# A change to a kernel

A Trainium2 kernel in Tile. Each change is traced through the code before it is run; then its result is given, and at the end why.

## The inputs

From the reference program:

~~~python
D_MODEL = 1024
BATCH = 1
SEQ = 1024
DEPTH = 2
N_META = 16
H_A = 4
QK_NOPE = 128
QK_ROPE = 64
V_DIM = 128
Q_LORA = 256
KV_LORA = 128
ROPE_THETA = 10000.0
Q_BLOCK = 128
H_B = 8
N_B = 64
RW = H_B * N_B
DECAY_LORA = 64
AAA_LORA = 64
GATE_LORA = 128
VRES_LORA = 32
RWKV_GN_EPS = 64e-5
MIX = H_A * V_DIM + RW
MLA_COLS = Q_LORA + KV_LORA + QK_ROPE
RWKV_COLS = 3 * RW + 2 * DECAY_LORA + 2 * AAA_LORA + GATE_LORA
IN_COLS = MLA_COLS + RWKV_COLS
N_GROUPS = 4
EXPERTS_PER_GROUP = 8
N_EXPERTS = N_GROUPS * EXPERTS_PER_GROUP
TOP_K = 2
E_HID = 256
MOE_BLOCK = 128
DN_ALPHA = (2 * DEPTH) ** 0.25
DN_BETA = (8 * DEPTH) ** -0.25
LN_EPS = 1e-5
RMS_EPS = 1e-6
kernel_name = 'hymba_mla_rwkv7_hmoe_deepnorm_encoder'
~~~

The reference program's inputs, by name, type and shape:

~~~text
x: float32 [1, 1024, 1024]
positions: int32 [1, 1024]
meta_tokens: float32 [16, 1024]
emb_ln_g: float32 [1024]
emb_ln_b: float32 [1024]
w_in: float32 [2, 1024, 2368]
mla_q_norm: float32 [2, 256]
mla_kv_norm: float32 [2, 128]
mla_w_uq: float32 [2, 256, 768]
mla_w_ukv: float32 [2, 128, 1024]
mla_out_norm: float32 [2, 512]
rwkv_mu_prev: float32 [2, 1920]
rwkv_mu_next: float32 [2, 1920]
rwkv_w0: float32 [2, 2, 512]
rwkv_w2: float32 [2, 2, 64, 512]
rwkv_a0: float32 [2, 2, 512]
rwkv_a2: float32 [2, 2, 64, 512]
rwkv_g2: float32 [2, 128, 512]
rwkv_k_k: float32 [2, 512]
rwkv_k_a: float32 [2, 512]
rwkv_r_k: float32 [2, 8, 64]
rwkv_gn_g: float32 [2, 512]
rwkv_gn_b: float32 [2, 512]
rwkv_v0: float32 [1, 512]
rwkv_v1: float32 [1, 512, 32]
rwkv_v2: float32 [1, 32, 512]
w_out: float32 [2, 1024, 1024]
ln1_g: float32 [2, 1024]
ln1_b: float32 [2, 1024]
moe_w_group: float32 [2, 1024, 4]
moe_b_group: float32 [2, 4]
moe_w_expert: float32 [2, 1024, 32]
moe_b_expert: float32 [2, 32]
moe_w1: float32 [2, 32, 1024, 256]
moe_w3: float32 [2, 32, 1024, 256]
moe_w2: float32 [2, 32, 256, 1024]
ln2_g: float32 [2, 1024]
ln2_b: float32 [2, 1024]
~~~

## The kernel

This version passes the check below. Parts that the changes do not touch are left out, as marked.

~~~python
import math
from contextlib import ExitStack
import numpy as np
import concourse.bass as bass
import concourse.tile as tile
from concourse import mybir
from concourse._compat import with_exitstack
F32 = mybir.dt.float32
F32R = mybir.dt.float32r
BF16 = mybir.dt.bfloat16
I32 = mybir.dt.int32
AF = mybir.ActivationFunctionType
# ... lines 13 to 16 left out
DEPTH, D, SEQ, META = 2, 1024, 1024, 16
L = SEQ + META
PAD = 48
AHEAD = 5
LP = L + PAD
NC = LP // 64
# ... lines 23 to 79 left out
def _layout(x):
    o = {"x": x["x"].reshape(SEQ, D), "positions": x["positions"].reshape(1, SEQ), "meta": x["meta_tokens"]}
    for n in ("emb_ln_g", "emb_ln_b"):
        o[n] = x[n].reshape(1, D)
# ... lines 84 to 95 left out
    def cols(a):
        return a.reshape(DEPTH, -1, 128).transpose(0, 2, 1)
    v0 = np.stack([np.zeros_like(x["rwkv_v0"][0]), x["rwkv_v0"][0]])
    o["cp"] = np.ascontiguousarray(np.concatenate(
        [cols(x["rwkv_mu_prev"]), cols(x["rwkv_mu_next"]), cols(x["rwkv_w0"].reshape(DEPTH, -1)),
         cols(x["rwkv_a0"].reshape(DEPTH, -1)), cols(x["rwkv_k_k"]), cols(x["rwkv_k_a"]),
         cols(x["rwkv_r_k"].reshape(DEPTH, -1)), cols(x["mla_q_norm"]), cols(x["mla_kv_norm"]),
         cols(x["mla_out_norm"]), cols(x["rwkv_gn_g"]), cols(x["rwkv_gn_b"]), cols(v0)], 2))
    o["w2"] = x["rwkv_w2"].reshape(DEPTH, 128, 512)
    o["a2"] = x["rwkv_a2"].reshape(DEPTH, 128, 512)
    o["g2"] = x["rwkv_g2"]
    o["v1"] = np.ascontiguousarray(x["rwkv_v1"][0].reshape(4, 128, 32).transpose(1, 0, 2))
    o["v2"] = x["rwkv_v2"][0]
    o["w_out"] = np.ascontiguousarray(x["w_out"].reshape(DEPTH, 8, 128, D).transpose(0, 2, 1, 3))
    wr = np.concatenate([x["moe_w_group"], x["moe_w_expert"]], -1)
    o["w_rt"] = np.ascontiguousarray(wr.reshape(DEPTH, 8, 128, 36).transpose(0, 2, 1, 3))
    o["b_rt"] = np.concatenate([x["moe_b_group"], x["moe_b_expert"]], -1)
    w13 = np.concatenate([x["moe_w1"], x["moe_w3"]], -1).reshape(DEPTH, NE, 8, 128, 512).transpose(0, 1, 3, 2, 4)
    w2 = x["moe_w2"].reshape(DEPTH, NE, 2, 128, D).transpose(0, 1, 3, 2, 4)
    o["w_moe"] = np.concatenate([w13.reshape(DEPTH, NE, 128, 4096), w2.reshape(DEPTH, NE, 128, 2048)], -1)
    o["consts"] = _consts()
    return {k: np.ascontiguousarray(v) for k, v in o.items()}
def pool(tc, **kw):
    return tc.tile_pool(reuse_waits="tile", **kw)
class Pair:
    def __init__(self, hi, lo):
        self.hi, self.lo = hi, lo
    def __getitem__(self, k):
        return Pair(self.hi[k], self.lo[k])
class Block:
    def __init__(self, banks):
        self.banks = list(banks)
    def __getitem__(self, k):
# ... lines 129 to 136 stand in the diff
    cc = const.tile([128, NCC], F32, name="cc")
    nc.sync.dma_start(cc, I["consts"])
    def K(name):
        o, w = CC[name]
        return cc[:, o:o + w]
    ident = K("ident")
    def small(name, v):
        t = const.tile([128, 1], F32, name=name)
        nc.gpsimd.memset(t, v)
        return t
    mhalf = small("mhalf", -0.5)
    eps_rms = small("eps_rms", 1e-6)
    eps_kk = small("eps_kk", 1e-12)
    def mm3(o, a, b, start=True, stop=True):
        nc.tensor.matmul(o, a.hi, b.hi, start=start, stop=False)
        nc.tensor.matmul(o, a.hi, b.lo, start=False, stop=False)
        nc.tensor.matmul(o, a.lo, b.hi, start=False, stop=stop)
    def pair(pool, shape, name, **kw):
        return Pair(pool.tile(shape, F32R, name=name + "_hi", **kw), pool.tile(shape, F32R, name=name + "_lo", **kw))
    def split(dst, src, e_hi=None, e_lo=None):
        e_hi = e_hi or nc.scalar
        e_lo = e_lo or nc.vector
        if e_hi is nc.scalar:
            nc.scalar.activation(dst.hi, src, AF.Copy)
        else:
            e_hi.tensor_copy(dst.hi, src)
        e_lo.tensor_tensor(dst.lo, src, dst.hi.bitcast(F32), op=OP.subtract)
    def bcast_row(pool, ap, n, name, **kw):
        t = pool.tile([128, n], F32, name=name, **kw)
        nc.sync.dma_start(t, bass.AP(tensor=ap.tensor, offset=ap.offset, ap=[[0, 128], [1, n]]))
        return t
    def layer_norm(wk, x, n, g, b, res, total):
        st = wk.tile([128, 4], F32, name="ln_st", bufs=3)
        nm, ss, rs = st[:n, 0:1], st[:n, 1:2], st[:n, 2:3]
        nc.vector.tensor_scalar(nm, total, -1.0 / D, None, op0=OP.mult)
        nc.scalar.activation(res[:n], x[:n], AF.Square, bias=nm, accum_out=ss)
        nc.vector.tensor_scalar(ss, ss, 1.0 / D, 1e-5, op0=OP.mult, op1=OP.add)
        nc.gpsimd.tensor_tensor(rs, ss, mhalf[:n], op=OP.pow)
        nc.vector.scalar_tensor_tensor(x[:n], x[:n], nm, g[:n], op0=OP.add, op1=OP.mult)
        nc.vector.scalar_tensor_tensor(res[:n], x[:n], rs, b[:n], op0=OP.mult, op1=OP.add)
    TILES = [(i, 128, META + 128 * i) for i in range(NT)] + [(NT, META, 0)]
    def row0(i):
        return 128 * i
    trig = const.tile([128, L], F32, name="trig")
    with pool(tc, name="rope", bufs=1) as rp:
        pi = rp.tile([128, SEQ], I32, name="pi")
        pos_ap = I["positions"]
        nc.sync.dma_start(pi, bass.AP(tensor=pos_ap.tensor, offset=pos_ap.offset, ap=[[0, 128], [1, SEQ]]))
        pf = rp.tile([128, L], F32, name="pf")
        nc.vector.tensor_copy(pf[:, :META], K("iota128")[:, :META])
        nc.vector.tensor_copy(pf[:, META:], pi)
        nc.vector.tensor_scalar(pf[:, META:], pf[:, META:], float(META), None, op0=OP.add)
        nc.vector.tensor_scalar(pf, pf, K("freq"), None, op0=OP.mult)
        kf = rp.tile([128, L], F32, name="kf")
        ki = rp.tile([128, L], I32, name="ki")
        nc.vector.tensor_scalar(ki, pf, 1.0 / (2 * math.pi), None, op0=OP.mult)
        nc.vector.tensor_copy(kf, ki)
        c1 = 6.28125
        c2 = float(np.uint32(np.float32(2 * math.pi - c1).view(np.uint32) & np.uint32(0xFFFFE000)).view(np.float32))
        c3 = 2 * math.pi - c1 - c2
        for c in (c1, c2, c3):
            nc.vector.scalar_tensor_tensor(pf, kf, -c, pf, op0=OP.mult, op1=OP.add)
        for lim, op, add in ((math.pi, OP.is_gt, -1.0), (-math.pi, OP.is_lt, 1.0)):
            nc.vector.tensor_scalar(kf, pf, lim, add, op0=op, op1=OP.mult)
            nc.vector.scalar_tensor_tensor(pf, kf, 2 * math.pi, pf, op0=OP.mult, op1=OP.add)
        nc.vector.tensor_scalar(pf, pf, math.pi, -math.pi, op0=OP.min, op1=OP.max)
        nc.scalar.activation(trig[:64], pf[:64], AF.Sin, scale=0.5)
        nc.scalar.activation(trig[64:], pf[64:], AF.Sin)
# ... lines 205 to 210 stand in the diff
    def transposed(pp, hT, ht, n, col):
        for q in range(2):
            ps = pp.tile([128, 4, 128], F32, name="tp", bufs=2)
            for c in range(4):
                nc.tensor.transpose(ps[:, c, :n], ht[:n, (4 * q + c) * 128:(4 * q + c + 1) * 128], ident[:n, :n])
            split(hT[:, 4 * q:4 * q + 4, col:col + n], ps[:, :, :n])
    def embed(hT, pp):
        with pool(tc, name="embw", bufs=2, side="right") as wk:
            g = bcast_row(wk, I["emb_ln_g"], D, "eg", bufs=1)
            b = bcast_row(wk, I["emb_ln_b"], D, "eb", bufs=1)
            for i, n, col in TILES[NT:] + TILES[:NT]:
                xt = wk.tile([128, D], F32, name="xt", bufs=3)
                nc.sync.dma_start(xt[:n], I["x"][128 * i:128 * i + n] if i < NT else I["meta"])
                ht = wk.tile([128, D], F32, name="ht", bufs=3)
                tot = wk.tile([128, 1], F32, name="tot", bufs=3)
                nc.scalar.activation(ht[:n], xt[:n], AF.Copy, accum_out=tot[:n])
                layer_norm(wk, xt, n, g, b, ht, tot[:n])
                nc.scalar.dma_start(h_rows[0][row0(i):row0(i) + n], ht[:n])
                transposed(pp, hT, ht, n, col)
    def rsqrt_rows(wk, rows, name, c, div, eps, n, dst):
        total = c * n
        q = max(x for x in range(1, 129) if total % x == 0)
        w = total // q
        d1 = dram.tile([c, n], F32, name=name + "_d1", tag="rows_d1", bufs=2)
        d2 = dram.tile([c, n], F32, name=name + "_d2", tag="rows_d2", bufs=2)
        nc.sync.dma_start(d1[:], rows)
        t = wk.tile([128, 2, 20], F32, name="rsq", bufs=2)
        flat = bass.AP(tensor=d1.tensor, offset=d1.offset, ap=[[w, q], [1, w]])
        nc.sync.dma_start(t[:q, 0, :w], flat)
        nc.vector.tensor_scalar(t[:q, 0, :w], t[:q, 0, :w], 1.0 / div, eps, op0=OP.mult, op1=OP.add)
        nc.gpsimd.tensor_tensor(t[:q, 1, :w], t[:q, 0, :w], mhalf[:q].to_broadcast([q, w]), op=OP.pow)
        nc.sync.dma_start(bass.AP(tensor=d2.tensor, offset=d2.offset, ap=[[w, q], [1, w]]), t[:q, 1, :w])
# ... lines 243 to 246 left out
    def combine(li, gates, hT, pp):
        with pool(tc, name="cbw", bufs=2, side="right") as wk:
            g = bcast_row(wk, I["ln2_g"][li], D, "l2g", bufs=1)
            b = bcast_row(wk, I["ln2_b"][li], D, "l2b", bufs=1)
            for i, n, col in ([] if li == DEPTH - 1 else TILES[NT:]) + TILES[:NT]:
                ys = wk.tile([128, 2, D], F32, name="ys", bufs=3)
                nc.sync.dma_start(ys[:n], y_rows[li][2 * 128 * i:2 * (128 * i + n)].rearrange("(p j) d -> p j d", j=2))
                x = wk.tile([128, D], F32, name="hc", bufs=3)
                nc.sync.dma_start(x[:n], h_rows[2 * li + 1][row0(i):row0(i) + n])
# ... lines 256 to 261 left out
                h2 = wk.tile([128, D], F32, name="h2", bufs=3)
                layer_norm(wk, x, n, g, b, h2, tot[:n])
                if li == DEPTH - 1:
                    nc.scalar.dma_start(out[128 * i:128 * i + n], h2[:n])
                else:
                    nc.scalar.dma_start(h_rows[2 * li + 2][row0(i):row0(i) + n], h2[:n])
                    transposed(pp, hT, h2, n, col)
    prev = None
    for li in range(DEPTH):
        last = li == DEPTH - 1
        cp = lay.tile([128, NCP], F32, name="cp")
        nc.sync.dma_start(cp, I["cp"][li])
        dcp = lay.tile([128, 15 + 4 + 16 + 4 + 4], F32, name="dcp")
        def P(name, j=0):
            return cp[:, CP[name] + j:CP[name] + j + 1]
        mu0 = dcp[:, 0:15]
        nc.vector.tensor_tensor(mu0, cp[:, CP["mup"]:CP["mup"] + 15], cp[:, CP["mun"]:CP["mun"] + 15], op=OP.add)
        nc.vector.tensor_scalar(mu0, mu0, -1.0, 1.0, op0=OP.mult, op1=OP.add)
        hka, omka = dcp[:, 39:43], dcp[:, 15:19]
        nc.vector.tensor_scalar(hka, cp[:, CP["ka"]:CP["ka"] + 4], 0.5, None, op0=OP.mult)
        nc.vector.tensor_scalar(omka, cp[:, CP["ka"]:CP["ka"] + 4], -0.5, 1.0, op0=OP.mult, op1=OP.add)
        hb = dcp[:, 19:35]
        nc.vector.tensor_scalar(hb, cp[:, CP["w0"]:CP["w0"] + 16], 0.5, None, op0=OP.mult)
        hv0 = dcp[:, 35:39]
        nc.vector.tensor_scalar(hv0, cp[:, CP["v0"]:CP["v0"] + 4], 0.5, None, op0=OP.mult)
        yatt_d = dram.tile([4, 128, L], F32, name="yatt_d", tag="yatt_d", bufs=2)
        lat_d = dram.tile([4, 128, L], F32, name="lat_d", tag="lat_d", bufs=2)
        v_dram = dram.tile([4, 128, L], F32, name="v_dram", tag="v_dram", bufs=2)
        vt_d = dram.tile([LP, 512], F32, name="vt_d", tag="vt_d", bufs=2)
        g_dram = dram.tile([4, 128, L], F32, name="g_dram", tag="g_dram", bufs=2)
        bw_d = dram.tile([4, 128, LP], F32, name="bw_d", tag="bw_d", bufs=2)
        bon_d = dram.tile([4, 128, LP], F32, name="bon_d", tag="bon_d", bufs=2)
        kr_d = dram.tile([2, 128, NC, 4, 128], F32, name="kr_d", tag="kr_d", bufs=2)
        bk_d = dram.tile([2, 128, NC, 4, 128], F32, name="bk_d", tag="bk_d", bufs=2)
        pc = lay.tile([128, 2, 4, NC], F32, name="pc")
        with pool(tc, name="ip", bufs=1, side="right") as ip, pool(tc, name="ipw", bufs=2, side="right") as wp, \
                pool(tc, name="ipj", bufs=5, space=PSUM) as pj, \
                pool(tc, name="ipq", bufs=1, space=PSUM) as pq, \
                pool(tc, name="ipp", bufs=2, space=PSUM) as pp, ExitStack() as late:
            hT = pair(ip, [128, 8, L], "hT")
            if li == 0:
# ... lines 303 to 308 stand in the diff
                return pp.tile([128, 512], F32, name="tp")
            def block():
                return Block(pj.tile([128, 512], F32, name="pj") for _ in CH)
            def chunks(ps):
                return [(ps[:, j, :n], slice(c0, c0 + n)) for j, (c0, n) in enumerate(CH)]
            def project(blk):
                wr = wp.tile([128, 8, 128], F32, name="w_raw")
                nc.sync.dma_start(wr, I["w_in"][li, blk])
                w = pair(wp, [128, 8, 128], "w")
                nc.gpsimd.tensor_scalar(w.hi, wr, 1.0, None, op0=OP.mult)
                nc.gpsimd.tensor_tensor(w.lo, wr, w.hi.bitcast(F32), op=OP.subtract)
                ps = block()
                for j, (c0, n) in enumerate(CH):
                    for kc in range(8):
                        mm3(ps[:, j, :n], w[:, kc], hT[:, kc, c0:c0 + n], start=kc == 0, stop=kc == 7)
                return ps
            def shifted(b, u):
                ps = project(4 + b)
                raw = wk.tile([128, L + 2], F32, name="praw")
                nc.gpsimd.memset(raw[:, 0:1], 0.0)
                nc.gpsimd.memset(raw[:, L + 1:L + 2], 0.0)
                for src, s in chunks(ps):
                    nc.scalar.activation(raw[:, 1:L + 1][:, s], src, AF.Copy)
                    nc.scalar.activation(u[:, s], src, AF.Copy, scale=mu0[:, b:b + 1])
                nc.vector.scalar_tensor_tensor(u, raw[:, 0:L], P("mup", b), u, op0=OP.mult, op1=OP.add)
                nc.vector.scalar_tensor_tensor(u, raw[:, 2:L + 2], P("mun", b), u, op0=OP.mult, op1=OP.add)
            def padded(name, bufs):
                t = wk.tile([128, LP], F32, name=name, bufs=bufs)
                nc.gpsimd.memset(t[:, :PAD], 0.0)
                return t
            def turned(a, v):
                vt = wk.tile([128, NT + 1, 128], F32, name="sq")
                for q0 in range(0, NT + 1, 4):
# ... lines 342 to 355 left out
            def key(i):
                k = padded("k", 2)
                shifted(4 + i, k[:, PAD:])
                sq = wk.tile([128, LP], F32, name="sq")
                nc.scalar.activation(sq, k, AF.Square, scale=P("kk", i))
                rows = wk.tile([2, LP], F32, name="rows")
                for c0, n in CHP:
                    ps = pq.tile([128, 512], F32, name="tq")
                    nc.tensor.matmul(ps[:2, :n], K("sel"), sq[:, c0:c0 + n], start=True, stop=True)
                    nc.scalar.activation(rows[:, c0:c0 + n], ps[:2, :n], AF.Copy)
                kk = wk.tile([128, LP], F32, name="kk", bufs=2)
                rsqrt_rows(wk, rows, "kk", 2, 1.0, 1e-12, LP, kk)
                nc.vector.scalar_tensor_tensor(kk, k, P("kk", i), kk, op0=OP.mult, op1=OP.mult)
                return k, kk
# ... lines 370 to 378 left out
            def row(i):
                r = padded("r", 2)
                shifted(i, r[:, PAD:])
                return r
            def elementwise(i, k, kk, r):
                for q0, n in ((0, 9), (9, 8)):
# ... lines 385 to 387 left out
                    for d in range(2):
# ... lines 389 to 394 left out
                        eN = wk.tile([128, n, 65], F32, name="eN", bufs=2)
# ... lines 396 to 402 left out
                        nc.gpsimd.tensor_scalar(pc[:, d, i, q0:q0 + n, None], eN[:, :, j:j + 1], 1.0, None, op0=OP.mult)
# ... lines 404 to 406 left out
                        nc.scalar.dma_start(kr_d[d, :, q0:q0 + n, i], KR.rearrange("p c a t -> p c (a t)"))
# ... lines 408 to 416 left out
                        nc.scalar.dma_start(bk_d[d, :, q0:q0 + n, i], BK.rearrange("p c a t -> p c (a t)"))
# ... lines 418 to 429 left out
            def gate():
# ... lines 431 to 435 left out
                nc.sync.dma_start(g2, I["g2"][li])
                for a in range(4):
                    gt = wk.tile([128, L], F32, name="praw")
# ... lines 439 to 443 left out
                    nc.scalar.dma_start(g_dram[a], gt)
# ... lines 445 to 447 left out
            def normed(name, lats, gains):
                rows = wk.tile([2, LP], F32, name="rows")[:1, :L]
                ps = block()
                for q, (blk, t) in enumerate(lats):
                    sq = wk.tile([128, LP], F32, name="sq")
                    nc.scalar.activation(sq[:, :L], t, AF.Square)
                    for j, (c0, n) in enumerate(CH):
                        nc.tensor.matmul(ps[:1, j, :n], K("ones")[:, 0:1], sq[:, c0:c0 + n], start=q == 0,
                                         stop=q == len(lats) - 1)
                for src, s in chunks(ps):
                    nc.scalar.activation(rows[:, s], src[:1], AF.Copy)
                rs = wk.tile([128, LP], F32, name="sq")[:, :L]
                rsqrt_rows(wk, rows, name, 1, 128.0 * len(lats), 1e-6, L, rs)
                for (blk, t), g in zip(lats, gains):
                    nc.vector.scalar_tensor_tensor(t, t, g, rs, op0=OP.mult, op1=OP.mult)
                    nc.scalar.dma_start(lat_d[blk], t)
            def latent(blk):
                ps = project(blk)
                t = wl.tile([128, L], F32, name="lat")
                if blk < 3:
                    stretch(t, ps)
                else:
                    for src, s in chunks(ps):
                        nc.vector.tensor_tensor(t[:, s], src, trig[:, s], op=OP.mult)
                    ps = block()
                    for j, (c0, n) in enumerate(CH):
                        nc.tensor.matmul(ps[:, j, :n], K("dup"), t[:, c0:c0 + n], start=True, stop=True)
                    stretch(t, ps)
                    nc.scalar.dma_start(lat_d[3], t)
                return blk, t
            def value(a):
                v = wk.tile([128, L], F32, name="u", bufs=2)
                shifted(8 + a, v)
                nc.scalar.dma_start(v_dram[a], v)
                if li == 0:
                    nc.scalar.dma_start(v_first[a], v)
                    turned(a, v)
            def mixed():
                v1 = wk.tile([128, 512], F32, name="g2")[:, :128].rearrange("p (a b) -> p a b", a=4)
                nc.sync.dma_start(v1, I["v1"])
                v2 = wk.tile([PAD, 512], F32, name="vz")[:32]
                nc.sync.dma_start(v2, I["v2"])
                low = wk.tile([128, L], F32, name="praw")
                ps = block()
                for a in range(4):
                    v = wk.tile([128, L], F32, name="u", bufs=2)
                    nc.sync.dma_start(v, v_dram[a])
                    for j, (c0, n) in enumerate(CH):
                        nc.tensor.matmul(ps[:32, j, :n], v1[:, a], v[:, c0:c0 + n], start=a == 0, stop=a == 3)
                for src, s in chunks(ps):
                    nc.scalar.activation(low[:32, s], src[:32], AF.Copy)
                for a in range(4):
                    v = wk.tile([128, L], F32, name="u", bufs=2)
                    nc.sync.dma_start(v, v_dram[a])
                    vf = wk.tile([128, LP], F32, name="k", bufs=2)[:, :L]
                    nc.sync.dma_start(vf, v_first[a])
                    th = wk.tile([128, LP], F32, name="kk", bufs=2)[:, :L]
                    ps = block()
                    for j, (c0, n) in enumerate(CH):
                        nc.tensor.matmul(ps[:, j, :n], v2[:, a * 128:(a + 1) * 128], low[:32, c0:c0 + n], start=True,
                                         stop=True)
                    for src, s in chunks(ps):
                        nc.scalar.activation(th[:, s], src, AF.Tanh, bias=hv0[:, a:a + 1], scale=0.5)
                    nc.vector.tensor_tensor(vf, vf, v, op=OP.subtract)
                    nc.vector.scalar_tensor_tensor(th, th, 1.0, vf, op0=OP.add, op1=OP.mult)
                    nc.vector.scalar_tensor_tensor(v, th, 0.5, v, op0=OP.mult, op1=OP.add)
                    nc.scalar.dma_start(v_dram[a], v)
                    turned(a, v)
            z = wk.tile([PAD, 512], F32, name="vz")
            nc.gpsimd.memset(z, 0.0)
            nc.scalar.dma_start(vt_d[:PAD], z)
            wd, ad = padded("wd", 1), padded("ad", 1)
            w2 = wk.tile([128, 512], F32, name="w2")
            nc.sync.dma_start(w2, I["w2"][li])
            a2 = wk.tile([128, 512], F32, name="a2")
            nc.sync.dma_start(a2, I["a2"][li])
            def low_rank():
                shifted(12, wd[:, PAD:])
                nc.scalar.activation(wd[:, PAD:], wd[:, PAD:], AF.Tanh)
                shifted(13, ad[:, PAD:])
            kks, rs, lats = {}, {}, []
            if last:
                low_rank()
                kks[0] = key(0)
                rs[0] = row(0)
                kks[1] = key(1)
                lats.append(latent(2))
# ... lines 535 to 556 stand in the diff
                kks[0] = key(0)
                rs[0] = row(0)
                kks[1] = key(1)
                lats.append(latent(2))
                normed("kv", lats[:1], [P("kvn")])
                elementwise(0, *kks.pop(0), rs.pop(0))
                rs[1] = row(1)
                lats.append(latent(0))
                lats.append(latent(1))
                normed("q", lats[1:], [P("qn", 0), P("qn", 1)])
                kks[2] = key(2)
                elementwise(1, *kks.pop(1), rs.pop(1))
                latent(3)
                rs[2] = row(2)
                value(0)
                kks[3] = key(3)
                elementwise(2, *kks.pop(2), rs.pop(2))
                rs[3] = row(3)
                value(1)
                value(2)
# ... lines 577 to 582 stand in the diff
                pool(tc, name="atv", bufs=1) as ap_, pool(tc, name="atw", bufs=2) as wk, \
                pool(tc, name="atp", bufs=1, space=PSUM) as pp, pool(tc, name="ats", bufs=2, space=PSUM) as sp, \
                pool(tc, name="atx", bufs=1, space=PSUM) as op_:
            def bank():
                return pp.tile([128, 512], F32, name="tr", bufs=3)
            wkv = pair(at, [128, 2, 512], "wkv")
            wq = pair(at, [128, 2, 4, 256], "wq")
            cqn = pair(at, [128, 2, L], "cqn")
            ckn = pair(at, [128, L], "ckn")
            kpe = pair(ak, [128, L], "kpe")
            V = pair(ap_, [128, NT + 1, 512], "V")
            uq = I["w_uq"][li].rearrange("p q h x -> p q (h x)")
            def raws():
                while True:
                    yield wr_.tile([128, L], F32, name="yatt")
                    yield wr_.tile([128, L], F32, name="yatt")
                    yield wr_.tile([128, L], F32, name="rs", bufs=1)
            rw = raws()
            for j, (blk, dst) in enumerate(((2, ckn), (0, cqn[:, 0]), (1, cqn[:, 1]), (3, kpe))):
                raw = next(rw)
                nc.sync.dma_start(raw, lat_d[blk])
                split(dst, raw)
                if j < 3:
                    raw = next(rw)[:, :1024]
                    nc.sync.dma_start(raw, uq[:, j - 1] if j else I["w_ukv"][li].rearrange("p a b -> p (a b)"))
                    dst = wq[:, j - 1] if j else wkv
                    split(dst, raw.rearrange("p (a b) -> p a b", b=dst.hi.shape[-1]))
            tiles = TILES[:NT + (not last)]
            groups = [[0, 1] if last else [NT, 0, 1], [2, 3], [4, 5], [6, 7]]
            class Unit:
                pass
            def scores(hd, dst, n, col, k0, w):
                mm3(dst, hd.qn[:, col:col + n], hd.kn[:, k0:k0 + w], stop=False)
                nc.tensor.matmul(dst, hd.qp[:, col:col + n], kpe.hi[:, k0:k0 + w], start=False, stop=False)
                nc.tensor.matmul(dst, hd.qp[:64, col:col + n], kpe.lo[:64, k0:k0 + w], start=False, stop=True)
            def head(h):
                hp = odd if h % 2 else even
                qn = pair(hp, [128, L], "qn")
                kn = pair(hp, [128, L], "kn")
                qp = hp.tile([128, L], F32R, name="qp")
                pr = wr_.tile([128, L], F32, name="yatt")
                for c0, n in CH:
# ... lines 625 to 627 left out
                    split(kn[:, s], ps[:, :n])
                    ps = bank()
                    for kc in range(2):
                        mm3(ps[:, :n], wq[:, kc, h, 128:], cqn[:, kc, s], start=kc == 0, stop=kc == 1)
                    nc.vector.tensor_tensor(pr[:, s], ps[:, :n], trig[:, s], op=OP.mult)
                    ps = bank()
                    for kc in range(2):
                        mm3(ps[:, :n], wq[:, kc, h, :128], cqn[:, kc, s], start=kc == 0, stop=kc == 1)
                    split(qn[:, s], ps[:, :n])
# ... lines 637 to 654 left out
                hd.yatt = wr_.tile([128, L], F32, name="yatt")
                if last:
                    nc.gpsimd.memset(hd.yatt[:, 0:META], 0.0)
                return hd
            def weights(u):
                u.Ps, off = [], 0
                hd = u.head
                for i in u.gr:
# ... lines 663 to 676 left out
                    u.Ps.append((p, n, off))
                    off += n
            def values(u):
# ... lines 680 to 682 left out
                for k0 in [*range(0, NT, per), NT]:
# ... lines 684 to 691 left out
                    pT = pair(wk, [128, 512], "pT", bufs=5)
                    sl = slice(0, len(ks) * w_g)
                    split(pT[:kw, sl], tp[:kw, sl])
# ... lines 695 to 698 left out
                nc.scalar.activation(hd.yatt[:, c0:c0 + w_g], po[:, :w_g], AF.Copy)
            def normed(hd):
                sq = wk.tile([128, L], F32, name="p", bufs=5)
                nc.scalar.activation(sq, hd.yatt, AF.Square)
# ... lines 703 to 713 left out
                rs = wr_.tile([128, L], F32, name="rs", bufs=1)
                for c0, n, at_ in ((META, SEQ, 0), (0, META, SEQ)):
                    nc.sync.dma_start(rs[:, c0:c0 + n],
                                      bass.AP(tensor=rms_d.tensor, offset=rms_d.offset + at_, ap=[[0, 128], [1, n]]))
                if hd.h < 3:
                    nc.gpsimd.tensor_tensor(rs, hd.yatt, rs, op=OP.mult)
                    nc.gpsimd.tensor_scalar(rs, rs, P("on", hd.h), None, op0=OP.mult)
                else:
                    nc.vector.scalar_tensor_tensor(rs, hd.yatt, P("on", hd.h), rs, op0=OP.mult, op1=OP.mult)
                nc.scalar.dma_start(yatt_d[hd.h], rs)
            ahead = None
            def bonus(a):
                for c0 in range(0, L, 208):
                    t = wk.tile([128, 2, 208], F32, name="bonus", bufs=2)
                    nc.sync.dma_start(t[:, 0], v_dram[a, :, c0:c0 + 208])
                    nc.sync.dma_start(t[:, 1], bw_d[a, :, PAD + c0:PAD + c0 + 208])
                    nc.gpsimd.tensor_tensor(t[:, 0], t[:, 0], t[:, 1], op=OP.mult)
                    nc.sync.dma_start(bon_d[a, :, PAD + c0:PAD + c0 + 208], t[:, 0])
            for h in range(4):
                bonus(h)
                hd = head(h)
                if h == 0:
                    for i, n, col in TILES:
                        ps = bank()
                        mm3(ps[:n], ckn[:, col:col + n], wkv[:, 1])
                        split(V[:n, i], ps[:n])
                for gr in groups:
                    u = Unit()
                    u.head, u.gr = hd, gr
                    weights(u)
                    if ahead is not None:
                        values(ahead)
                        if ahead.gr == groups[-1] and (h or -1 < 0):
                            normed(ahead.head if -1 < 0 else before)
                    ahead = u
# ... lines 749 to 758 stand in the diff
        if not last:
            nc.gpsimd.memset(lg[:, NT], 0.0)
        with mix, pool(tc, name="op", bufs=1) as op_, pool(tc, name="opw", bufs=2) as wk, \
                pool(tc, name="oww", bufs=1, side="right") as ow, pool(tc, name="opp", bufs=1, space=PSUM) as pp:
            wo, yTa = [], []
            for kc in range(8):
                raw = ow.tile([128, D], F32, name="wo_raw", bufs=2)
                nc.sync.dma_start(raw, I["w_out"][li, :, kc])
                wo.append(pair(ow, [128, D], f"wo{kc}"))
                split(wo[kc], raw, nc.scalar, nc.gpsimd)
                if kc < 4:
                    raw = ow.tile([128, L], F32, name="y_raw", bufs=2)
                    nc.sync.dma_start(raw, yatt_d[kc])
                    yTa.append(pair(ow, [128, L], f"yTa{kc}"))
                    split(yTa[kc], raw)
            wr = op_.tile([128, 8, 36], F32, name="wr")
            nc.sync.dma_start(wr, I["w_rt"][li])
            br = bcast_row(op_, I["b_rt"][li], 36, "br")
            g = bcast_row(op_, I["ln1_g"][li], D, "l1g")
            b = bcast_row(op_, I["ln1_b"][li], D, "l1b")
            for i, n, col in tiles:
                ht = wk.tile([128, D], F32, name="hres")
                nc.sync.dma_start(ht[:n], h_rows[2 * li][row0(i):row0(i) + n])
                yr = pair(wk, [128, 4, 128], "yr")
                split(yr[:, :, :n], yTr[:, :, col:col + n])
                ps = pp.tile([128, D], F32, name="po", bufs=2)
                for j in range(2):
                    for kc in range(8):
                        y = yTa[kc][:, col:col + n] if kc < 4 else yr[:, kc - 4, :n]
                        mm3(ps[:n, j * 512:(j + 1) * 512], y, wo[kc][:, j * 512:(j + 1) * 512],
                            start=kc == 0, stop=kc == 7)
                tot = wk.tile([128, 1], F32, name="tot")
                nc.vector.scalar_tensor_tensor(ht[:n], ht[:n], ALPHA, ps[:n], op0=OP.mult, op1=OP.add,
                                               accum_out=tot[:n])
                h1 = wk.tile([128, D], F32, name="h1")
                layer_norm(wk, ht, n, g, b, h1, tot[:n])
                nc.scalar.dma_start(h_rows[2 * li + 1][row0(i):row0(i) + n], h1[:n])
                h1T = wk.tile([128, 8, 128], F32, name="h1T", bufs=1)
                for q in range(2):
                    tp = pp.tile([128, 4, 128], F32, name="tp", bufs=2)
                    for c in range(4):
                        nc.tensor.transpose(tp[:, c, :n], h1[:n, (4 * q + c) * 128:(4 * q + c + 1) * 128], ident[:n, :n])
                    nc.scalar.activation(h1T[:, 4 * q:4 * q + 4, :n], tp[:, :, :n], AF.Copy)
                pl = pp.tile([128, 36], F32, name="pl")
# ... lines 803 to 808 stand in the diff
        prev = gates
    combine(DEPTH - 1, prev, None, None)
def moe_layer(tc, I, li, last, K, split, mm3, rt_stack, rt, lg, gates, h1_rows, y_rows, tiles, dram):
    nc = tc.nc
    ident = K("ident")
    nt = len(tiles)
    n_rows = nt * 128 if last else L
    V = nc.vector
    def bc(ap, shape):
        return ap.to_broadcast(shape)
    VS = rt.tile([128, NE], I32, name="VS")
    XS = rt.tile([128, NE], I32, name="XS")
    M = rt.tile([128, 2, nt, NE], F32, name="M")
    rk = rt.tile([128, 2, nt], F32, name="rk")
    cnt = rt.tile([128, NE], F32, name="cnt")
    nbi = rt.tile([1, 1], I32, name="nbi")
    mo = rt_stack.enter_context(pool(tc, name=f"mo{li}", bufs=2))
    with pool(tc, name="rtw", bufs=1) as wk, pool(tc, name="rtp", bufs=1, space=PSUM) as pp:
        def first(src, mx, iota, w, name):
            e = wk.tile([128, nt, w], F32, name=name)
            V.tensor_tensor(e, src, bc(mx, [128, nt, w]), op=OP.is_equal)
            V.scalar_tensor_tensor(e, e, -100.0, bc(iota[:, None, :], [128, nt, w]), op0=OP.mult, op1=OP.add)
            m = wk.tile([128, nt, 1], F32, name=name + "m")
            V.tensor_reduce(m, e, op=OP.min, axis=AX.X)
            V.tensor_tensor(e, e, bc(m, [128, nt, w]), op=OP.is_equal)
            return e
        gl = lg[:, :, 0:4]
        t4 = wk.tile([128, nt, 4], F32, name="t4")
        s1 = wk.tile([128, nt, 8], F32, name="s1")
        gm, gs, m0, es, m1, e1 = (s1[:, :, j:j + 1] for j in range(6))
        V.tensor_reduce(gm, gl, op=OP.max, axis=AX.X)
        V.tensor_tensor(t4, gl, bc(gm, [128, nt, 4]), op=OP.subtract)
# ... lines 841 to 891 left out
        V.tensor_scalar(em, pt, 0.0, K("slot"), op0=OP.is_equal, op1=OP.mult)
# ... lines 893 to 904 left out
    with pool(tc, name="mop", bufs=1, space=PSUM) as pp:
        def weights(src):
            r = []
            for q in range(3):
                raw = wk.tile([128, 2048], F32, name="raw", bufs=5)
                nc.sync.dma_start(raw, src(q))
                w = Pair(*(wk.tile([128, 2048], F32R, name="w" + n, bufs=6) for n in ("hi", "lo")))
                split(w, raw, nc.scalar, nc.gpsimd if q == 2 else V)
                r.append(w)
            return r
        def turned(x):
            xT = Pair(*(wk.tile([128, 8, 128], F32R, name="xT" + n) for n in ("hi", "lo")))
            for q in range(2):
# ... lines 918 to 920 left out
                split(xT[:, 4 * q:4 * q + 4], tp)
            return xT
        def expert(w, xT, vs):
            ph = pp.tile([128, 512], F32, name="ph", bufs=2)
            for kc in range(8):
                mm3(ph, xT[:, kc], w[kc // 4][:, kc % 4 * 512:(kc % 4 + 1) * 512], start=kc == 0, stop=kc == 7)
# ... lines 927 to 934 left out
            split(aT, tp[:, 0:2])
            py = pp.tile([128, D], F32, name="py", bufs=2)
            for j in range(2):
                for c in range(2):
                    mm3(py[:, j * 512:(j + 1) * 512], aT[:, c], w[2][:, c * D + j * 512:c * D + (j + 1) * 512],
                        start=c == 0, stop=c == 1)
            y = wk.tile([128, D], F32, name="y")
# ... lines 942 to 949 left out
        xs = [wk.tile([128, D], F32, name=f"xs{q}", bufs=1) for q in range(2)]
        for x in xs:
            nc.gpsimd.memset(x, 0.0)
        def of(e):
            return weights(lambda q: I["w_moe"][li, e, :, q * 2048:(q + 1) * 2048])
# ... lines 955 to 965 left out
        with tc.If(n_over > 0), pool(tc, name="ov", bufs=1) as ov:
            ini = ov.tile([128, 16], I32, name="ini")
            V.tensor_copy(ini, bc(K("slot"), [128, 16]))
# ... lines 969 to 1004 left out
            with tc.For_i(0, n_over, 1) as blk:
                be = ov.tile([1, 1], I32, name="be", bufs=1)
# ... lines 1007 to 1013 left out
                w = weights(lambda q: I["w_moe"][li, bass.ds(ev, 1), :, q * 2048:(q + 1) * 2048]
                            .rearrange("a p f -> p (a f)"))
                expert(w, turned(xs[0]), vs[:, 0:1])
def rwkv(tc, li, last, K, P, pc, kr_d, bk_d, bon_d, g_dram, vt_d, yT, mhalf):
# ... lines 1018 to 1020 left out
    stack = ExitStack()
# ... lines 1022 to 1031 left out
    def saved(q):
        return [en(pool(tc, name=f"rw{x}{q}", bufs=2, side="right")) for x in "ts"]
    kb = en(pool(tc, name="rwb", bufs=2, side="right"))
    svs = [saved(0)]
    ws = en(pool(tc, name="rwv", bufs=1, side="right"))
    wk = en(pool(tc, name="rww", bufs=1, side="right"))
    svs.append(saved(1))
    def grams(runs, sv):
# ... lines 1040 to 1044 left out
        at, u0 = [], 0
        for d, c0, n in runs:
# ... lines 1047 to 1049 left out
            for o, h in enumerate(HALF):
                nc.sync.dma_start(T[h, us, o], kr_d[d, h, c0:c0 + n].rearrange("p c i x -> p (c i) x"))
            cs = bk_d[d, :, c0:c0 + n].rearrange("p c i (a t) -> p (c i) a t", a=2)
# ... lines 1053 to 1075 left out
        for u in range(U):
            nc.scalar.activation(BK[:, u], BK[:, u], AF.Copy, scale=pc[:, at[u][0], at[u][2], at[u][1]:at[u][1] + 1])
# ... lines 1078 to 1151 left out
    def chain(job, s, Y):
        T, _, AR, BT, units = s
        for d, c in job:
            ring = rings.pop((d, c))
# ... lines 1156 to 1178 left out
            if more:
                nring = rings[d, orders[d][pos + 1]]
                sp = ch.tile([128, 4, 64], F32, name="sp", bufs=2)
                for o in range(2):
                    a = HALF[o]
                    nc.gpsimd.tensor_tensor(sp[a], ring[a, :, o], pc[a, d, :, c:c + 1].to_broadcast([64, 4, 64]),
# ... lines 1185 to 1197 left out
            if want:
# ... lines 1199 to 1208 left out
                if all(touched.get(x, 0) == 2 for x in tile_):
                    ends.append(tile_)
    def finish(cs):
# ... lines 1212 to 1226 left out
        nc.sync.dma_start(bg[:, 0, :, :n], bon_d[:, :, PAD + col:PAD + col + n].rearrange("i p t -> p i t"))
        nc.sync.dma_start(bg[:, 1, :, :n], g_dram[:, :, col:col + n].rearrange("i p t -> p i t"))
# ... lines 1229 to 1245 left out
    def stage(k, j):
        if j < len(jobs):
# ... lines 1248 to 1255 left out
            else:
                chain(job, gs.pop(j), Ys.pop(j))
# ... lines 1258 to 1262 left out
    for j in range(len(jobs)):
        for k in range(4):
            stage(3 - k, j + k)
        while ends:
            cs = ends.pop(0)
            finish(cs)
            finished.append(NT if cs[0] == 0 else (cs[0] - 1) // 2)
    stack.close()
    return finished
def kernel(**inputs):
# ... lines 1273 to 1276 left out
    feed, I = {}, {}
    for name, a in arrays.items():
        feed[f"in_{name}_dram"] = a
        I[name] = nc.dram_tensor(f"in_{name}_dram", a.shape, mybir.dt.from_np(a.dtype), kind="ExternalInput").ap()
    out = nc.dram_tensor("out_0_dram", (SEQ, D), F32, kind="ExternalOutput").ap()
    with tile.TileContext(nc, schedule_with_timeline_sim=True) as tc:
        hybrid_encoder(tc, I, out)
    r = run_bass_kernel_spmd(nc, [feed], core_ids=[0])
    return r.results[0]["out_0_dram"].reshape(1, SEQ, D)
~~~

## The check

Each version is built for the chip and then run in the instruction-level simulator with its race detector on. The run must end, and the outputs must be finite and agree with the reference within bounds. A version can fail by a data race, a semaphore race, a deadlock, NaN or inf, wrong values, a read of memory that it has not written, or a refusal by the build. The simulator fills memory that was never written with NaN and refuses most reads of bytes that still belong to an earlier tile. Tile gives a tile its slot at its first write; tiles of one tag take their slots in the order in which the code first writes them, while other ready work may be reordered; a deadlock over slots is found when the kernel is built.

## Change 1, to the kernel above

~~~diff
--- before.py
+++ after.py
@@ -129,8 +129,12 @@
         rows, j, cols = k
         return self.banks[j][rows, cols]
 @with_exitstack
-def hybrid_encoder(ctx: ExitStack, tc: tile.TileContext, I, out):
+def hybrid_encoder(ctx: ExitStack, tc: tile.TileContext, I, out, O=None, stop=None):
     nc = tc.nc
+    O = O or {}
+    def dump(name, ap):
+        if name in O:
+            nc.sync.dma_start(O[name], ap)
     const = ctx.enter_context(pool(tc, name="const", bufs=1))
     lay = ctx.enter_context(pool(tc, name="lay", bufs=2))
     dram = ctx.enter_context(pool(tc, name="dram", bufs=1, space=DRAM))
@@ -205,6 +209,7 @@
         nc.vector.tensor_tensor(trig[:64], trig[:64], trig[:64], op=OP.mult)
         nc.vector.tensor_scalar(trig[:64], trig[:64], -2.0, 1.0, op0=OP.mult, op1=OP.add)
         nc.vector.tensor_scalar(trig[64:], trig[64:], K("sgn")[64:], None, op0=OP.mult)
+    dump("trig", trig)
     h_rows = [dram.tile([L if i < 2 * DEPTH - 1 else SEQ, D], F32, name=f"h_rows{i}") for i in range(2 * DEPTH)]
     y_rows = [dram.tile([2 * L if i < DEPTH - 1 else 2 * SEQ, D], F32, name=f"y_rows{i}") for i in range(DEPTH)]
     v_first = dram.tile([4, 128, L], F32, name="v_first")
@@ -303,6 +308,8 @@
                 embed(hT, pp)
             else:
                 combine(li - 1, prev, hT, pp)
+            if stop == "emb":
+                return
             wk = late.enter_context(pool(tc, name="ipk", bufs=1))
             wl = late.enter_context(pool(tc, name="ipl", bufs=2))
             def bank():
@@ -535,22 +542,22 @@
                 normed("kv", lats[:1], [P("kvn")])
                 elementwise(0, *kks.pop(0), rs.pop(0))
                 rs[1] = row(1)
-                value(0)
-                value(1)
-                kks[2] = key(2)
-                elementwise(1, *kks.pop(1), rs.pop(1))
-                value(2)
-                rs[2] = row(2)
-                value(3)
-                mixed()
-                kks[3] = key(3)
-                elementwise(2, *kks.pop(2), rs.pop(2))
-                rs[3] = row(3)
                 lats.append(latent(0))
                 lats.append(latent(1))
                 normed("q", lats[1:], [P("qn", 0), P("qn", 1)])
+                kks[2] = key(2)
+                elementwise(1, *kks.pop(1), rs.pop(1))
+                value(0)
+                value(1)
+                rs[2] = row(2)
+                value(2)
+                value(3)
+                kks[3] = key(3)
+                mixed()
+                elementwise(2, *kks.pop(2), rs.pop(2))
+                rs[3] = row(3)
+                latent(3)
                 elementwise(3, *kks.pop(3), rs.pop(3))
-                latent(3)
                 gate()
             else:
                 low_rank()
@@ -577,6 +584,13 @@
                 elementwise(3, *kks.pop(3), rs.pop(3))
                 value(3)
                 gate()
+        for nm, t in (("kr", kr_d), ("bk", bk_d), ("bon", bon_d), ("gg", g_dram), ("vd", v_dram)):
+            if li == 0 and nm in O:
+                nc.sync.dma_start(O[nm], t)
+        if li == 0 and "pc" in O:
+            nc.sync.dma_start(O["pc"], pc)
+        if stop == "proj":
+            return
         with pool(tc, name="at", bufs=1, side="right") as at, pool(tc, name="ate", bufs=1, side="right") as even, \
                 pool(tc, name="atk", bufs=1, side="right") as ak, pool(tc, name="atr", bufs=2, side="right") as wr_, \
                 pool(tc, name="ato", bufs=1) as odd, \
@@ -749,10 +763,20 @@
                 before = hd
             values(ahead)
             normed(ahead.head)
+        if li == 0 and "yatt" in O:
+            nc.sync.dma_start(O["yatt"], yatt_d)
+        if stop == "mla":
+            return
         moe, mix = ExitStack(), ExitStack()
         rt = moe.enter_context(pool(tc, name=f"rt{li}", bufs=1))
         yTr = mix.enter_context(pool(tc, name="yr", bufs=1)).tile([128, 4, L], F32, name="yTr")
         finished = rwkv(tc, li, last, K, P, pc, kr_d, bk_d, bon_d, g_dram, vt_d, yTr, mhalf)
+        if li == 0 and "yrw" in O:
+            nc.sync.dma_start(O["yrw"].rearrange("a p x -> p a x"), yTr)
+        if stop == "rwkv":
+            mix.close()
+            moe.close()
+            return
         nt = NT if last else NT + 1
         tiles = [TILES[i] for i in finished]
         lg = rt.tile([128, nt, 36], F32, name="lg")
@@ -803,6 +827,11 @@
                 for kc in range(8):
                     nc.tensor.matmul(pl[:n], h1T[:, kc, :n], wr[:, kc], start=kc == 0, stop=kc == 7)
                 nc.vector.tensor_tensor(lg[:n, i], pl[:n], br[:n], op=OP.add)
+        if li == 0 and "h1" in O:
+            nc.sync.dma_start(O["h1"], h_rows[1])
+        if stop == "oproj":
+            moe.close()
+            return
         gates = lay.tile([128, 2, NT + 1], F32, name="gates")
         moe_layer(tc, I, li, last, K, split, mm3, moe, rt, lg, gates, h_rows[2 * li + 1], y_rows[li], TILES[:nt], dram)
         moe.close()
~~~

### Trace

1. The hunks in diff order.
   - Signature: adds `O=None, stop=None`, `O = O or {}` and a helper `dump`.
   - After trig: `dump("trig", trig)`.
   - After embed/combine: `if stop == "emb": return`.
   - `if last:` branch: reorders `value`, `mixed`, `key`, `elementwise`, `latent` and `normed`. Tags touched include `k`, `kk`, `r`, `u`, `praw`, `sq`, `rows`, `vz`, `g2`, `lat`, PSUM `pj`, `tq`, `tp`, and the DRAM tensors `v_dram`, `vt_d`, `lat_d`, `kr_d`, `bk_d`.
   - After the projection pools: optional DMAs of `kr_d`, `bk_d`, `bon_d`, `g_dram`, `v_dram`, `pc`, and a stop.
   - After attention, rwkv and output projection: the same sort of optional dump and stop.

2. Do the dumps emit anything? `kernel` calls `hybrid_encoder(tc, I, out)`, so `O` is `{}` and `stop` is `None`. Every `name in O`, `nm in O` and `"pc" in O` is false, and every `stop == "..."` is false. The tuple over `kr_d` to `v_dram` only names tiles that already exist. The loop variables `nm` and `t` are locals of `hybrid_encoder`; the nested functions shown assign their own `t`. No instruction is added, and these hunks close on that call line.

3. The layer with `last` false takes the `else` branch, which the diff does not edit. Only li = 1 changes. Its new order is: low_rank, key0, row0, key1, latent2, normed kv, elementwise0, row1, latent0, latent1, normed q, key2, elementwise1, value0, value1, row2, value2, value3, key3, mixed, elementwise2, row3, latent3, elementwise3, gate.

4. Data order first. Does `mixed` still read written values? It loads `nc.sync.dma_start(v, v_dram[a])` for a = 0..3; `value(a)` writes `v_dram[a]` by `nc.scalar.dma_start(v_dram[a], v)`, and all four calls precede `mixed`. `v_first` was written in layer 0. In this layer `value` skips `turned`, since `li == 0` is false; only `mixed` turns. Tile tracks these DRAM accesses, so no stale read arises here.

5. The latents: `lats` gets latent2, then latent0 and latent1, so `lats[1:]` is two entries with gains qn0, qn1. Tag `lat` in `wl` has two buffers: latent2 is read out by `normed("kv")` before the third tile is needed. latent3 takes a third turn after `normed("q")`. This matches the pattern of the other branch and closes on the DMA `nc.scalar.dma_start(lat_d[blk], t)`, the last reader.

6. Tag `r`, two buffers (`padded("r", 2)`): row0 and row1 fill both if elementwise0 has not finished, but elementwise0 precedes row1. row2 comes after elementwise1 and row3 after elementwise2. At most one or two are live, and no reader of a needed slot is traced after its claimant.

7. Tag `k`, two buffers (`k = padded("k", 2)`); `kk` likewise has `bufs=2`. By hand:
   - key0: k0 in slot A. key1: k1 in slot B. Both are live.
   - elementwise0 reads k0 and kk0, so A is freed.
   - key2: k2 in A. elementwise1 reads k1, so B is freed.
   - key3: k3 in B. Now A holds k2 and B holds k3. Both are still to be read, by elementwise2 and elementwise3, which come later.
   - mixed, a = 0: `vf = wk.tile([128, LP], F32, name="k", bufs=2)[:, :L]`, first written by `nc.sync.dma_start(vf, v_first[a])`. It needs A or B. `th = wk.tile([128, LP], F32, name="kk", bufs=2)[:, :L]` needs a `kk` slot, with kk2 and kk3 held in the same way.

   In the earlier version `mixed` stood before key3, so only k2 and kk2 were live. One slot of each tag was left for vf0, vf1, vf2 and vf3 to take in turn. Now there is none.

8. Can elementwise2 run ahead and free A? Tile may reorder ready work, so tracing order alone does not settle it. The question is whether elementwise2 can get all its own tiles while `mixed` stalls at its first `vf`.

   What `mixed` holds or has queued at that point:
   - `low` in `praw` (one buffer), read by the matmuls for a = 0..3, so it is held to the end of the loop.
   - `v2` in `vz` and two `u` slots.
   - the a = 0 block in `pj`. `CH` must cover 1040 columns with at most 512 per bank, so three banks per block. Those banks are drained only by the Tanh into `th`, which has no slot. The a = 1 block needs three more and `pj` has five.
   - `turned(a, v)` for a = 0..3, each with an `sq` tile (one buffer) and some PSUM tile. Its `v` depends on `vf` and `th`, so its first writes cannot occur.

   Tiles of one tag are first written in code order. So any elementwise2 tile under `k`, `kk`, `praw`, `u`, `sq`, `pj` or the PSUM tag of `turned` stands behind a tile that waits for elementwise2 itself.

9. What does elementwise2 need? It must form decay and key-mix factors from `wd`, `ad` with `w2`, `a2`; those are low-rank products, so a matmul output in PSUM is needed. The PSUM pools there have three tags only: `pj`, `tq` and `tp`. `pj` is blocked by step 8. The helper `bank()` gives `tp` (two buffers), and `key` uses `tq` (one buffer). The body of `elementwise` (lines 385 to 429) and most of `turned` are left out, so which of `tp` and `tq` each uses cannot be read, nor which SBUF tags.

10. Correction of scope for step 8: the cycle is certain only where elementwise2 shares a tag with the stalled part of `mixed`. If it used private SBUF tags, and a PSUM tag that `turned` does not use, it could be lifted ahead, and `vf` would then take A. Given three PSUM tags, one already blocked, and one-buffer scratch tags reused throughout `wk` (`praw`, `sq`, `u`, `kk`), an entirely private set looks unlikely.

11. After the stall nothing else frees a slot: elementwise3 reads k3 but stands behind row3, whose `shifted` claims `praw` behind `low`. `low` is read last by the a = 3 matmuls, which wait for `pj`, which waits for `th`. That route is closed on printed lines, so B cannot be freed first. Only elementwise2 lifted early could break the stall.

12. Other places: moving latent3 before elementwise3 only takes `w_raw`, `w`, `pj`, `lat`; kk3 and k3 stay live with no further claimants. value2 and value3 before key3 use `u` and `praw`, released in sequence.

13. Weighing: the dumps are inert and the data dependencies hold. The one fault is `mixed` claiming `k` and `kk` slots while k2, k3, kk2 and kk3 wait for readers traced after it. Slot cycles are found when the kernel is built, so this would be met first. The forecast is a deadlock; the remaining chance lies in the unseen tags of `elementwise` permitting it to run early.

Verdict before the run: it deadlocks (chance of passing: 10 in 100).

### Result

The version deadlocked.

~~~text
DeadlockException: Deadlock detected!
Tile eN_17962 (needed by I-17963, InstMemset from kernel.py::406) is waiting for a slot of tag 'eN' (without tag= or offset=, a tile's tag is its name) of pool 'ipk' (bufs=2); all of that tag's slots are held by eN_17884, eN_17918.
Tile k_17732 (needed by I-17733, InstDMACopy from kernel.py::510) is waiting for a slot of tag 'k' (without tag= or offset=, a tile's tag is its name) of pool 'ipk' (bufs=2); all of that tag's slots are held by k_16837, k_17581.
Tile w_hi_18378 (needed by I-18380, InstTensorScalarPtr from kernel.py::325) is waiting for a slot of tag 'w_hi' (without tag= or offset=, a tile's tag is its name) of pool 'ipw' (bufs=2); all of that tag's slots are held by w_hi_18034, w_hi_18126.
Tile praw_18113 (needed by I-18114, InstMemset from kernel.py::335) is waiting for a slot of tag 'praw' (without tag= or offset=, a tile's tag is its name) of pool 'ipk' (bufs=1); all of that tag's slots are held by praw_17703.
Tile u_17802 (needed by I-17803, InstDMACopy from kernel.py::508) is waiting for a slot of tag 'u' (without tag= or offset=, a tile's tag is its name) of pool 'ipk' (bufs=2); all of that tag's slots are held by u_17730, u_17766.
Tile pj_17773 (needed by I-17776, InstMatmult from kernel.py::514) is waiting for a slot of tag 'pj' (without tag= or offset=, a tile's tag is its name) of pool 'ipj' (bufs=5); all of that tag's slots are held by pj_17735, pj_17736, pj_17737, pj_17771, pj_17772.
Tile kk_17734 (needed by I-17741, InstActivation from kernel.py::517) is waiting for a slot of tag 'kk' (without tag= or offset=, a tile's tag is its name) of pool 'ipk' (bufs=2); all of that tag's slots are held by kk_16943, kk_17687.
If the tiles on a line above must be live at the same time, raise bufs= for their tag or give some of them another tag.
  line 1311, in kernel: with tile.TileContext(nc, schedule_with_timeline_sim=True) as tc:
~~~

## Trying a fix

Step 7 found it: `k_17732` is the `vf` of `mixed`, and both `k` slots are held by `k_16837` and `k_17581`; `kk_17734` meets `kk_16943` and `kk_17687`. A repair can leave one slot of each tag: `mixed()` before `key(3)`, the passing order.

~~~diff
--- before.py
+++ after.py
@@ -553,6 +553,6 @@
                 value(2)
                 value(3)
+                mixed()
                 kks[3] = key(3)
-                mixed()
                 elementwise(2, *kks.pop(2), rs.pop(2))
                 rs[3] = row(3)
~~~

Only `k` and `kk` of key 2 are then live at `mixed()`, so the other slot of each tag serves its four turns in sequence, and all four `value` calls still precede it. No tile or byte is added. The remaining risk is the rest of the reordering, including latent 0 and 1 before key 2, and latent 3 before elementwise 3. Their two `lat` slots are released by `normed`, but unseen bodies could hide a second fault. That weighs little. Chance of passing: 90 in 100.

The patched version passed the check.

The run confirms that moving `mixed()` before `key(3)` clears the slot cycle and that the other reordering passes the check; it was not run on a chip. The patch cures the fault for the check and adds no more order than needed. It gives up only the change's placing of key 3 ahead of `mixed()`. Calling `mixed()` after `elementwise(2, ...)` would keep that placing and should also leave a slot free, but no run tested it.

## Why change 1 failed

A slot frees only after its tile's last access, read or write, and tiles of one tag are first written in code order, by the settled Tile behaviour. A helper that takes one more slot than is free waits for a reader to free one; if the readers that could do so need something queued behind the helper, neither can go on. Before the change, `mixed()` stood before `key(3)`, and the slot of each tag that key 3 had not yet claimed served its turns.

On a chip. The build stops while the instructions are being ordered, so no program exists and nothing reaches a chip.

The trace in hindsight. The forecast was right, and step 7 decided it. Step 8's count of three banks for each block and five in `pj` is confirmed by the five tiles held there, and step 11's `praw` wait by `praw_17703`. Step 10's doubt, resting on left-out lines, is partly settled: elementwise2 likely started early, since two `eN` tiles were placed and a third waited, yet it did not free `k` or `kk`; which shared tag stopped it stays unprinted. Step 9's "a matmul output in PSUM is needed" was a guess from left-out lines. Step 11 says that the route through elementwise 3 is closed on printed lines, which goes too far: the `praw` wait of row 3 is printed, but whether elementwise 3's reads of `k` need that row lies in left-out lines. Three details are false on printed lines, though none changes the forecast. Step 10 calls `u` and `kk` one-buffer tags, but both have `bufs=2`. Step 9 says that the SBUF tags of `elementwise` cannot be read, but its `name="eN", bufs=2` is printed. Step 5 gives latent3 a third turn, but it is the fourth `lat` tile. The patched version shows that the rest of the reordering, the early latents included, hid no second fault.

To carry over. When calls in a branch are reordered, count for each shared tag the live tiles whose last reader is traced later; a helper that borrows the tag by name, as `mixed` borrows `k` and `kk`, needs a slot that is free at its new place, or one that a reader can free without needing anything queued behind the helper.
